# Splitting the first layer's opening modulation, scaling and first v product into low and high feature halves, with a halved weight load

A Trainium2 kernel in raw Bass, reviewed for correctness before it was run.

## The reference

~~~python
import math
import jax, jax.numpy as jnp
from jax import lax
import numpy as np
D_MODEL = 1024
BATCH = 1
SEQ = 256
DEPTH = 2
DEC_BATCH = 8
DEC_SEQ = 4
PAST_LEN = 2048
PAGE_SIZE = 128
A_WIDTH = D_MODEL
A_GROUPS = 8
A_GROUP_DIM = A_WIDTH // A_GROUPS
A_CHUNK = 128
R_HEADS = 4
R_QK_DIM = D_MODEL // R_HEADS
R_V_DIM = 2 * R_QK_DIM
R_QK_WIDTH = R_HEADS * R_QK_DIM
R_V_WIDTH = R_HEADS * R_V_DIM
R_CHUNK = 128
ROPE_BASE = 10000.0
IN_COLS = 2 * A_WIDTH + 2 * R_QK_WIDTH + 2 * R_V_WIDTH + 2 * D_MODEL
N_GROUPS = 4
EXPERTS_PER_GROUP = 8
N_EXPERTS = N_GROUPS * EXPERTS_PER_GROUP
TOP_K = 2
EXPERT_DIM = 256
EPS = 1e-6
kernel_name = "hybrid_gmlp_retention_hmoe_decode_step"
def rmsnorm(x, g):
    xf = x.astype(jnp.float32)
    y = xf * lax.rsqrt(jnp.mean(xf * xf, axis=-1, keepdims=True) + EPS)
    return (y * g.astype(jnp.float32)).astype(x.dtype)
def layernorm(x, g, b):
    xf = x.astype(jnp.float32)
    mu = jnp.mean(xf, axis=-1, keepdims=True)
    var = jnp.mean(jnp.square(xf - mu), axis=-1, keepdims=True)
    y = (xf - mu) * lax.rsqrt(var + EPS) * g.astype(jnp.float32) + b.astype(jnp.float32)
    return y.astype(x.dtype)
def head_groupnorm(y):
    mu = jnp.mean(y, axis=-1, keepdims=True)
    var = jnp.mean(jnp.square(y - mu), axis=-1, keepdims=True)
    return (y - mu) * lax.rsqrt(var + EPS)
def rotary(x, pos):
    half = x.shape[-1] // 2
    inv_freq = jnp.power(ROPE_BASE, -jnp.arange(half, dtype=jnp.float32) / half)
    ang = pos.astype(jnp.float32)[:, None] * inv_freq[None, :]
    cos = jnp.cos(ang)[None, :, None, :]
    sin = jnp.sin(ang)[None, :, None, :]
    xf = x.astype(jnp.float32)
    x1, x2 = xf[..., :half], xf[..., half:]
    return jnp.concatenate([x1 * cos - x2 * sin, x1 * sin + x2 * cos], axis=-1)
def chunk_spatial_gating(u, v, w_s, b_s):
    B, T, _ = v.shape
    t_pad = -(-T // A_CHUNK) * A_CHUNK
    vp = jnp.pad(v, ((0, 0), (0, t_pad - T), (0, 0)))
    n = t_pad // A_CHUNK
    vg = vp.reshape(B, n, A_CHUNK, A_GROUPS, A_GROUP_DIM)
    causal = jnp.tril(jnp.ones((A_CHUNK, A_CHUNK), dtype=bool))
    ws = jnp.where(causal[None], w_s, jnp.zeros_like(w_s))
    mixed = jnp.einsum("gts,bnsgc->bntgc", ws, vg) + b_s.T[None, None, :, :, None]
    mixed = mixed.reshape(B, t_pad, A_WIDTH)[:, :T]
    return u * mixed
def retention(q, k, v, r0, chunk):
    B, T, H, dk = q.shape
    dv = v.shape[-1]
    n = T // chunk
    log_g = jnp.log1p(-jnp.power(2.0, -5.0 - jnp.arange(H, dtype=jnp.float32)))
    idx = jnp.arange(chunk, dtype=jnp.float32)
    diff = idx[:, None] - idx[None, :]
    decay_mask = jnp.where(diff >= 0, jnp.exp(log_g[:, None, None] * jnp.maximum(diff, 0.0)), 0.0)
    xi = jnp.exp(log_g[:, None] * (idx + 1.0))
    zeta = jnp.exp(log_g[:, None] * (chunk - 1.0 - idx))
    chunk_decay = jnp.exp(log_g * chunk)
    def to_chunks(a):
        return a.astype(jnp.float32).reshape(B, n, chunk, H, a.shape[-1]).transpose(1, 0, 3, 2, 4)
    qc, kc, vc = to_chunks(q), to_chunks(k), to_chunks(v)
    def step(r, inp):
        qi, ki, vi = inp
        scores = jnp.einsum("bhtd,bhsd->bhts", qi, ki) * decay_mask[None]
        inner = jnp.einsum("bhts,bhse->bhte", scores, vi)
        cross = jnp.einsum("bhtd,bhde->bhte", qi, r) * xi[None, :, :, None]
        r_new = r * chunk_decay[None, :, None, None] + jnp.einsum("bhsd,bhse->bhde", ki * zeta[None, :, :, None], vi)
        return r_new, inner + cross
    r_final, out = lax.scan(step, r0.astype(jnp.float32), (qc, kc, vc))
    out = out.transpose(1, 0, 3, 2, 4).reshape(B, T, H, dv)
    return out, r_final
def token_mixing(h, pos, r0, p, l):
    B, T, _ = h.shape
    z = h @ p["w_in"][l]
    sizes = [A_WIDTH, A_WIDTH, R_QK_WIDTH, R_QK_WIDTH, R_V_WIDTH, R_V_WIDTH, D_MODEL, D_MODEL]
    u, v, q, k, vr, gr, ga, gb = jnp.split(z, np.cumsum(sizes)[:-1].tolist(), axis=-1)
    u = jax.nn.gelu(u)
    v = layernorm(jax.nn.gelu(v), p["ln_v_g"][l], p["ln_v_b"][l])
    a = chunk_spatial_gating(u, v, p["w_s"][l], p["b_s"][l])
    q = rotary(q.reshape(B, T, R_HEADS, R_QK_DIM), pos)
    k = rotary(k.reshape(B, T, R_HEADS, R_QK_DIM), pos) * (R_QK_DIM ** -0.5)
    vr = vr.reshape(B, T, R_HEADS, R_V_DIM)
    chunk = R_CHUNK if T % R_CHUNK == 0 else T
    y, r_new = retention(q, k, vr, r0, chunk)
    y = head_groupnorm(y).reshape(B, T, R_V_WIDTH).astype(h.dtype)
    b = jax.nn.silu(gr) * y
    merged = jax.nn.sigmoid(ga) * (a @ p["w_a_out"][l]) + jax.nn.sigmoid(gb) * (b @ p["w_b_out"][l])
    return merged @ p["w_o"][l], r_new.astype(r0.dtype), v
def hier_moe(h, p, l):
    B, T, D = h.shape
    N = B * T
    x = h.reshape(N, D)
    g_logits = (x @ p["w_router_group"][l] + p["b_router_group"][l]).astype(jnp.float32)
    g_prob = jax.nn.softmax(g_logits, axis=-1)
    g_w, g_idx = lax.top_k(g_prob, 1)
    e_logits = (x @ p["w_router_expert"][l] + p["b_router_expert"][l]).astype(jnp.float32)
    e_logits = e_logits.reshape(N, N_GROUPS, EXPERTS_PER_GROUP)
    sel = jnp.broadcast_to(g_idx[:, :, None], (N, 1, EXPERTS_PER_GROUP))
    e_in = jnp.take_along_axis(e_logits, sel, axis=1)[:, 0]
    e_val, e_idx = lax.top_k(e_in, TOP_K)
    e_w = jax.nn.softmax(e_val, axis=-1) * g_w
    expert_id = g_idx * EXPERTS_PER_GROUP + e_idx
    combine = jnp.sum(jax.nn.one_hot(expert_id, N_EXPERTS, dtype=jnp.float32) * e_w[..., None], axis=1)
    gate = jnp.einsum("nd,edf->nef", x, p["w_gate"][l])
    up = jnp.einsum("nd,edf->nef", x, p["w_up"][l])
    hid = jax.nn.silu(gate) * up * combine[..., None].astype(x.dtype)
    out = jnp.einsum("nef,efd->nd", hid, p["w_down"][l])
    return out.reshape(B, T, D)
def run_trunk(x, c, pos, r_init, p):
    r_out, v_out = [], []
    silu_c = jax.nn.silu(c)
    for l in range(DEPTH):
        mod = silu_c @ p["w_mod"][l] + p["b_mod"][l]
        sh1, sc1, gt1, sh2, sc2, gt2 = jnp.split(mod[:, None, :], 6, axis=-1)
        h = rmsnorm(x, p["norm1_g"][l]) * (1.0 + sc1) + sh1
        if r_init is None:
            r0 = jnp.zeros((x.shape[0], R_HEADS, R_QK_DIM, R_V_DIM), jnp.float32)
        else:
            r0 = r_init[l]
        mix, r_new, v_rows = token_mixing(h, pos, r0, p, l)
        x = x + gt1 * mix
        h = rmsnorm(x, p["norm2_g"][l]) * (1.0 + sc2) + sh2
        x = x + gt2 * hier_moe(h, p, l)
        r_out.append(r_new)
        v_out.append(v_rows)
    return rmsnorm(x, p["final_g"]), jnp.stack(r_out), jnp.stack(v_out)
def setup_inputs(seed: int = 0) -> dict:
    key = jax.random.key(seed)
    ks = jax.random.split(key, 24)
    nrm = jax.random.normal
    D = D_MODEL
    f32 = jnp.float32
    return {
        "x_prompt": nrm(ks[0], (BATCH, SEQ, D), f32),
        "x_sample": nrm(ks[1], (DEC_BATCH, DEC_SEQ, D), f32),
        "state_ret": 0.05 * nrm(ks[2], (DEPTH, DEC_BATCH, R_HEADS, R_QK_DIM, R_V_DIM), f32),
        "c_prompt": nrm(ks[3], (BATCH, D), f32),
        "c_sample": nrm(ks[4], (DEC_BATCH, D), f32),
        "w_mod": 0.5 * D ** -0.5 * nrm(ks[5], (DEPTH, D, 6 * D), f32),
        "b_mod": 0.02 * nrm(ks[6], (DEPTH, 6 * D), f32),
        "norm1_g": 1.0 + 0.02 * nrm(ks[7], (DEPTH, D), f32),
        "w_in": D ** -0.5 * nrm(ks[8], (DEPTH, D, IN_COLS), f32),
        "ln_v_g": 1.0 + 0.02 * nrm(ks[9], (DEPTH, A_WIDTH), f32),
        "ln_v_b": 0.02 * nrm(ks[10], (DEPTH, A_WIDTH), f32),
        "w_s": A_CHUNK ** -0.5 * nrm(ks[11], (DEPTH, A_GROUPS, A_CHUNK, A_CHUNK), f32),
        "b_s": 1.0 + 0.02 * nrm(ks[12], (DEPTH, A_GROUPS, A_CHUNK), f32),
        "w_a_out": A_WIDTH ** -0.5 * nrm(ks[13], (DEPTH, A_WIDTH, D), f32),
        "w_b_out": R_V_WIDTH ** -0.5 * nrm(ks[14], (DEPTH, R_V_WIDTH, D), f32),
        "w_o": D ** -0.5 * nrm(ks[15], (DEPTH, D, D), f32),
        "norm2_g": 1.0 + 0.02 * nrm(ks[16], (DEPTH, D), f32),
        "w_router_group": D ** -0.5 * nrm(ks[17], (DEPTH, D, N_GROUPS), f32),
        "b_router_group": 0.01 * nrm(ks[18], (DEPTH, N_GROUPS), f32),
        "w_router_expert": D ** -0.5 * nrm(ks[19], (DEPTH, D, N_EXPERTS), f32),
        "b_router_expert": 0.01 * nrm(ks[20], (DEPTH, N_EXPERTS), f32),
        "w_gate": D ** -0.5 * nrm(ks[21], (DEPTH, N_EXPERTS, D, EXPERT_DIM), f32),
        "w_up": D ** -0.5 * nrm(ks[22], (DEPTH, N_EXPERTS, D, EXPERT_DIM), f32),
        "w_down": EXPERT_DIM ** -0.5 * nrm(ks[23], (DEPTH, N_EXPERTS, EXPERT_DIM, D), f32),
        "final_g": 1.0 + 0.02 * nrm(jax.random.fold_in(key, 99), (D,), f32),
    }
def reference(x_prompt, x_sample, state_ret, c_prompt, c_sample, w_mod, b_mod, norm1_g, w_in,
              ln_v_g, ln_v_b, w_s, b_s, w_a_out, w_b_out, w_o, norm2_g, w_router_group,
              b_router_group, w_router_expert, b_router_expert, w_gate, w_up, w_down, final_g):
    p = dict(w_mod=w_mod, b_mod=b_mod, norm1_g=norm1_g, w_in=w_in, ln_v_g=ln_v_g, ln_v_b=ln_v_b,
             w_s=w_s, b_s=b_s, w_a_out=w_a_out, w_b_out=w_b_out, w_o=w_o, norm2_g=norm2_g,
             w_router_group=w_router_group, b_router_group=b_router_group,
             w_router_expert=w_router_expert, b_router_expert=b_router_expert,
             w_gate=w_gate, w_up=w_up, w_down=w_down, final_g=final_g)
    pos_prompt = jnp.arange(x_prompt.shape[1], dtype=jnp.int32)
    pos_sample = PAST_LEN + jnp.arange(x_sample.shape[1], dtype=jnp.int32)
    y_prompt, state_ret_prompt, _ = run_trunk(x_prompt, c_prompt, pos_prompt, None, p)
    y_sample, state_ret_sample, state_chunk_v_sample = run_trunk(x_sample, c_sample, pos_sample, state_ret, p)
    return (y_prompt, y_sample, state_ret_prompt, state_ret_sample, state_chunk_v_sample)
_drawn_inputs = setup_inputs
def setup_inputs(seed=0):
    import zlib
    import numpy as np
    out = dict(_drawn_inputs(seed))
    spreads = {}
    factors = {'ln_v_g': 2.761,
     'ln_v_b': 2.86,
     'b_s': 7.474,
     'norm2_g': 3.329,
     'b_router_group': 8.0,
     'b_router_expert': 6.963,
     'final_g': 2.856}
    for name, (base, spread) in spreads.items():
        noise = np.random.default_rng([zlib.crc32(name.encode()), seed]).standard_normal(out[name].shape)
        drawn = base * np.exp(spread * noise) if base else spread * noise
        out[name] = __import__('jax').numpy.asarray(drawn.astype(out[name].dtype))
    for name, factor in factors.items():
        out[name] = (out[name] * factor).astype(out[name].dtype)
    return out
~~~

## The kernel before

This version passed the check below.

Parts that the change does not touch are left out, as marked.

~~~python
import math
from contextlib import ExitStack
import numpy as np
import concourse.bass as bass
from concourse import mybir
D = 1024
SEQ = 256
DEPTH = 2
NB, NT = 8, 4
NS = NB * NT
TOK = SEQ + NS
PAST = 2048
P = 128
KT = D // P
HEADS, DK, DV = 4, 256, 512
QKW, VW = HEADS * DK, HEADS * DV
GROUPS, PER_GROUP, FE = 4, 8, 256
NE = GROUPS * PER_GROUP
ROWS = 1 + NB
EPS = 1e-6
SLOT = 4096
RING = 4
CAP = 64
OCAP = 128
PACK = 2 * TOK
HEAD = TOK + CAP
TAIL = PACK - HEAD
HGW = PACK + OCAP
PAIRS = NE // 2
NOVER = (2 * TOK) // (CAP + 1)
MODS = 12
SLOT_STEPS = (
    [("mod", i) for i in range(MODS)] + [(kind, i) for kind in ("v", "u", "ga", "a", "q", "k") for i in range(2)]
    + [("vr", i) for i in range(4)] + [("gr", i) for i in range(4)] + [("st", i) for i in range(NB)]
    + [("gb", 0), ("gb", 1)] + [("b", i) for i in range(4)] + [("o", 0), ("o", 1)]
)
SLOT_OF = {s: n for n, s in enumerate(SLOT_STEPS)}
TOKEN_SLOTS = len(SLOT_STEPS)
MOE_SLOTS = NE // 2 * 3
LAYER_SLOTS = TOKEN_SLOTS + MOE_SLOTS
AHEAD = 6
LATE_FINAL = [(2,), (2, 3)]
def layer_steps(l):
    early = [("mod", (0, i)) for i in range(4)] + [("fold", "start"), ("scale", 1), ("affine", 1)] if l == 0 else [("affine", 1)]
    begin = [("rstd", 1)] + early
    gmlp = (
        [("v", 0), ("v", 1), ("u", 0), ("lnfold", 0), ("u", 1), ("lnfold", 1), ("mix", 0), ("mix", 1), ("ga", 0)]
        + [("mix", 2), ("mix", 3)] + [("mixs", j) for j in range(4)]
        + [("ga", 1), ("a", 0), ("a", 1)]
    )
    late = [("mod", (l, i)) for i in (range(4, MODS) if l == 0 else range(AHEAD, 10))]
    columns = [(kind, i) for kind in ("q", "k") for i in range(2)] + [("vr", i) for i in range(4)]
    spread = []
    for n, step in enumerate(columns):
        spread += [step] + late[n:n + 1]
        if n == min(len(late), len(columns) - 1):
            spread += [("fold", "token"), ("scale", 2)]
    retention = (
        [("kts", 0), ("scs", 0), ("kt", 0), ("sc", 0)]
        + [("gr", 0), ("st", 0), ("gr", 1), ("st", 1), ("gr", 2), ("st", 2), ("gr", 3), ("st", 3)]
        + [("r1", 0), ("gb", 0), ("st", 4), ("y", 0), ("f", 0), ("fout", 0), ("kt", 1), ("sc", 1), ("st", 5), ("r1", 1), ("y", 1), ("f", 1), ("fout", 1)]
        + [("kt", 2), ("sc", 2), ("st", 6), ("r1", 2), ("y", 2), ("kt", 3), ("sc", 3), ("st", 7), ("r1", 3), ("y", 3)] + ([] if 3 in LATE_FINAL[l] else [("f", 3), ("fout", 3)])
        + [("ysum", 0), ("gb", 1), ("bts", 0)] + [("bt", i) for i in range(8)]
        + [("b", i) for i in range(4)]
    )
    ahead = [("mod", (1, i)) for i in range(4)] if l == 0 else [("mod", (1, 10)), ("mod", (1, 11)), ("f", 3), ("busy", 6)]
    group = ("fold", "next" if l == 0 else "gate")
    route = (
        [("ssq", 2), ("o", 0), ("o", 1), ahead[0], ("rstd", 2), ahead[1], ("f", 2), ("affine", 2), ("fout", 2), ("logits", 0), ("htok", 0)]
        + [ahead[2]] + ([("busy", 3)] if l == 0 else [("fout", 3)]) + [("place", 0), ahead[3], ("gather", 0), ("offsets", 0), group]
    )
    return begin + gmlp + spread + retention + route
STEPS = [layer_steps(l) for l in range(DEPTH)]
LAST_MODS = [[("mod", (1, i)) for i in range(4, AHEAD)], []]
GROUPS_OF_MODS = {
    (0, "start"): [(0, i) for i in range(4)],
    (0, "token"): [(0, i) for i in range(4, MODS)],
    (1, "token"): [(1, i) for i in range(AHEAD, 10)],
    (1, "gate"): [(1, 10), (1, 11)],
    (0, "next"): [(1, i) for i in range(4)],
    (0, "last"): [(1, i) for i in range(4, AHEAD)],
}
FOLD_OF = {m: (l, name, n) for (l, name), group in GROUPS_OF_MODS.items() for n, m in enumerate(group)}
YBANK = 7
RIDE = P + NS
SEVEN_KINDS = ("u", "ga", "a", "q", "k", "vr", "gr")
SEVEN_TILES = ["m1", "m3", "c11", "m5", "m6", "m7", "m4"]
def seven(step):
    kind, i = step
    return kind in SEVEN_KINDS or kind in ("v", "b") and i >= 1
SEVEN_AT = {s: n for n, s in enumerate((l, s) for l in range(DEPTH) for s in STEPS[l] if seven(s))}
BENT_AT = {s: n for n, s in enumerate((l, s) for l in range(DEPTH) for s in STEPS[l] if seven(s) and s[0] in ("v", "u", "ga", "gr"))}
def tiles_of(step, l):
# ... lines 94 to 98 left out
    if kind in ("u", "ga", "a", "q", "k", "gb", "o"):
        return ["c0", "c1", "c2", "c3"]
    if kind == "mod":
        return ["modp"]
    if kind == "b":
# ... lines 104 to 109 left out
        return ["y1"]
    if kind == "f":
        return ["f0", "f1"]
    if kind == "htok":
        return ["lgt"] + [f"h{j}" for j in range(5)]
    if kind == "place":
        return ["pos", "cnt"]
    if kind == "gather":
        return [f"g{k}" for k in range(KT // 2)] + ["ob"] + [f"g{k}" for k in range(KT // 2, KT)]
    if kind in ("ysum", "offsets", "ssq", "scale", "affine", "fold", "rstd", "busy", "fout"):
        return []
    if kind == "logits":
        return ["lg"]
    return ["t"]
TILES, used = {}, [0] * 8
def use(key, b):
    TILES[key] = (b, used[b])
    used[b] += 1
turn, waiting = 0, None
# ... lines 129 to 134 left out
for _l in range(DEPTH):
    if _l == 0:
        use((0, "ss1"), YBANK)
    for _s in STEPS[_l]:
# ... lines 139 to 142 left out
        for _t in tiles_of(_s, _l):
# ... lines 144 to 147 left out
            turn += 1
        if _s[0] == "mod" or _s[0] == "fold" and waiting is not None and FOLD_OF[waiting[1][1]][0:2] == (_l, _s[1]):
            use_fold(YBANK if _s in (("fold", "next"), ("fold", "gate")) else None)
        if _s[0] == "mod":
# ... lines 152 to 165 left out
LOADS, LAST_TILE = [], {}
for _l in range(DEPTH):
    for _s in STEPS[_l]:
        kind, i = _s
        if kind == "mod":
            LOADS.append((_l, _s))
            LAST_TILE[_l, _s] = (_l, _s, "modp")
        elif _s in SLOT_OF:
            LOADS.append((_l, _s))
            if kind != "st":
                LAST_TILE[_l, _s] = (_l, _s, tiles_of(_s, _l)[-1])
    for _p in range(PAIRS):
        for _q in range(3):
            LOADS.append((_l, ("pair", _p, _q)))
            LAST_TILE[_l, ("pair", _p, _q)] = (_l, ("pair", _p), "gu" if _q < 2 else "y1")
    for _s in LAST_MODS[_l]:
        LOADS.append((_l, _s))
        LAST_TILE[_l, _s] = (_l, _s, "modp")
LOAD_AT = {key: n for n, key in enumerate(LOADS)}
assert len(LOADS) == DEPTH * LAYER_SLOTS
HALVED = [key[1][0] == "pair" for key in LOADS]
REST_TURN = [sum(HALVED[n % RING:n + 1:RING]) for n in range(len(LOADS))]
MOD_TURN = {m: n for n, m in enumerate(key[1][1] for key in LOADS if key[1][0] == "mod")}
STATE_TURN, _stores = {}, [0] * RING
for _key in LOADS:
    if _key[1][0] == "st":
        r = LOAD_AT[_key] % RING
        _stores[r] += 1
        STATE_TURN[_key] = _stores[r]
def row_of(key):
    l, step = key
    if step[0] == "mod":
        m, i = step[1]
        return m * LAYER_SLOTS + SLOT_OF["mod", i]
    if step[0] == "pair":
        return l * LAYER_SLOTS + TOKEN_SLOTS + 3 * step[1] + step[2]
    return l * LAYER_SLOTS + SLOT_OF[step]
CONSTS = {}
# ... lines 204 to 214 left out
CW = _at
CFIRST = P + ROWS + 1
PFIRST = 6 * KT + 2 * KT
PARAMS = {}
# ... lines 219 to 225 left out
PW = _at
def decay(head):
    return math.log1p(-(2.0 ** (-5 - head)))
def constants():
# ... lines 230 to 243 left out
    pos = np.concatenate([np.arange(SEQ), np.tile(PAST + np.arange(NT), NB)]).astype(f)
# ... lines 245 to 277 left out
QK_AT = 0
MERGED_AT = QK_AT + 2 * KT * TOK
VV_AT = MERGED_AT + KT * TOK
SG_AT = VV_AT + 2 * VW + DV
WORK = SG_AT + 2 * VW + DV
TURNS = 6
SUM_BANKS = (6, 7, 2, 3, 4, 5)
VARS = 3 + 2 * HEADS + 1
LN_DONE = 3
B_DONE = 2 * HEADS + 1
NORMS = 2 * DEPTH
SAMPLES = slice(SEQ, TOK)
TTILES = ((0, P), (1, P), (2, NS))
def build(nc, stream, consts, params, x_in, c_in, gfin, y_out, state_out, state_sample_out, v_out):
    f32, i32 = mybir.dt.float32, mybir.dt.int32
    ALU, ACT, AX = mybir.AluOpType, mybir.ActivationFunctionType, mybir.AxisListType
    with ExitStack() as ctx:
        def sb(name, shape, dt=f32):
            return ctx.enter_context(nc.sbuf_tensor(name, shape, dt))
        def sem(name):
            return ctx.enter_context(nc.semaphore(name))
# ... lines 299 to 327 left out
        ps = [ctx.enter_context(nc.psum_tensor(f"ps{b}", [P, 512], f32)) for b in range(8)]
# ... lines 329 to 470 left out
        y_stored = sem("y_stored")
        def bank(key):
            return TILES[key][0]
        def wait_reads(eng, keys, free=None):
# ... lines 475 to 491 left out
        def made(ins, key):
            ins.then_inc(acc_ready[bank(key)], 1)
        def taken(ins, key):
            ins.then_inc(acc_free[bank(key)], 1)
        def xs_of(p):
            return first_xs if p == 0 else xs[p % 2]
        def norm_of(l, n):
            return 2 * l + n - 1
        RIGHT, LEFT = slice(P, TOK), slice(0, P)
# ... lines 501 to 515 left out
            dst = uT if kind == "u" else merged
            return [dst[:, 4 * i + 2 * n:4 * i + 2 * n + 2, t] for t, n in ((RIGHT, 0), (RIGHT, 1), (LEFT, 1), (LEFT, 0))]
        def out_of(l, step, name):
            cols, width = 1 if step[0] == "b" else 2, P if step[0] in ("v", "vr", "gr") else RIDE
            return cut(ps[bank((l, step, name))][:, 0:cols * width], cols, width)
        def tiles(l, step, names):
            return [(l, step, name) for name in names]
        def mod_of(l):
            return mods[:, l, :, :]
        def row(ap, index):
            return ap[bass.ds(index, 1), :, :].rearrange("o p w -> (o p) w")
        block = ctx.enter_context(nc.Block())
        @block.sync
        def _(sp):
            def load(n):
                sp.dma_start(ring[n % RING][:, :], row(stream, row_of(LOADS[n]))).then_inc(slot_loaded[n % RING], 16)
            def load_half(n, half):
                cols = slice(half * SLOT // 2, (half + 1) * SLOT // 2)
                landed = rest_of_slot if half else slot_loaded
                sp.dma_start(ring[n % RING][:, cols], row(stream, row_of(LOADS[n]))[:, cols]).then_inc(landed[n % RING], 16)
            sp.dma_start(cT[:, :, :], c_in).then_inc(c_loaded, 16)
            sp.dma_start(xT[:, :, :], x_in).then_inc(x_loaded, 16)
            sp.dma_start(prm[:, 0:PFIRST], params[0, :, 0:PFIRST]).then_inc(head_loaded, 16)
            sp.dma_start(bias_next[:, :], params[1, :, 0:6 * KT]).then_inc(head_loaded, 16)
            sp.dma_start(cst[:, 0:CFIRST], consts[:, 0:CFIRST]).then_inc(head_loaded, 16)
            for n in range(RING):
                load(n)
            for n in range(RING, len(LOADS)):
                if n == RING + 1:
                    sp.dma_start(cst[:, CFIRST:CW], consts[:, CFIRST:CW]).then_inc(rest_loaded, 16)
                    sp.dma_start(gfs[:, :], gfin).then_inc(rest_loaded, 16)
                    sp.dma_start(prm[:, PFIRST:PW], params[0, :, PFIRST:PW]).then_inc(params_loaded[0], 16)
                before = LOADS[n - RING]
                if before in STATE_TURN:
                    sp.wait_ge(state_stored[n % RING], 16 * STATE_TURN[before])
                elif HALVED[n] and HALVED[n - RING] and before[1][2] < 2:
                    sp.wait_ge(half_read, before[0] * PAIRS + before[1][1] + 1)
                else:
                    wait_made(sp, LAST_TILE[before])
                if HALVED[n]:
                    load_half(n, 0)
                    if HALVED[n - RING] and before[1][2] < 2:
                        wait_made(sp, LAST_TILE[before])
                    load_half(n, 1)
                else:
                    load(n)
            for half in range(4):
                sp.wait_ge(y_ready, 2 * half + 2)
                sp.dma_start(y_out[:, 2 * half:2 * half + 2, :], hT[:, 2 * half:2 * half + 2, :]).then_inc(y_stored, 16)
            sp.wait_ge(y_stored, 64)
            sp.wait_ge(rf_stored, 16 * HEADS * DEPTH)
        @block.gpsimd
        def _(pool):
# ... lines 569 to 571 left out
            def inverse_root(l, n):
# ... lines 573 to 577 left out
                pool.drain()
                pool.tensor_tensor(rstd[:, m:m + 1], rstd[:, m:m + 1], C("half"), ALU.pow).then_inc(rstd_ready, 1)
            for l in range(DEPTH):
                if l > 0:
                    pool.wait_ge(x_ready, (norm_of(l, 1) - 1) * KT + 1)
                    pool.dma_start(prm[:, PFIRST:PW], params[l, :, PFIRST:PW]).then_inc(params_loaded[l], 16)
                pool.wait_ge(params_loaded[l], 16)
# ... lines 585 to 591 left out
                for step in STEPS[l]:
# ... lines 593 to 619 left out
                    elif kind == "o":
                        for f in range(max(1, 4 * i), min(4 * i + 4, KT - 1)):
                            pool.wait_ge(square_ready, norm_of(l, 2) * KT + f + 1)
                            if f > 1:
                                pool.drain()
# ... lines 625 to 648 left out
        def _(pe):
# ... lines 650 to 652 left out
            def transposed(out, in_, ident):
                return mm(out, in_, ident, True, True, is_transpose=True)
            def slot(l, key):
                n = LOAD_AT[l, key]
                pe.wait_ge(slot_loaded[n % RING], 16 * (n // RING + 1))
                return ring[n % RING]
            def wait_rest(l, key):
                n = LOAD_AT[l, key]
                pe.wait_ge(rest_of_slot[n % RING], 16 * REST_TURN[n])
            def ss(m, key, f):
                if f == 0:
                    wait_free(pe, key)
                pe.wait_ge(square_ready, m * KT + f + 1)
                last = mm(ps[bank(key)][:, 0:TOK], ones[:, :], square[2 - (m + 1) % 2][:, f, :], f == 0, f == KT - 1)
                if f == KT - 1:
                    made(last, key)
            def feature_major(l, step, act, k_tiles=KT, cols=4, reads=(), merged_waits=False):
                w = cut(slot(l, step)[:, :], k_tiles, cols * P)
                for c in range(cols):
                    out = wait_free(pe, (l, step, f"c{c}"), reads if c == 0 else ())
                    for k in range(k_tiles):
                        if merged_waits and c == 0 and k in (0, 6):
                            pe.wait_ge(merged_ready, 2 * l + (1 if k == 0 else 2))
                        last = mm(out[:, 0:TOK], w[:, k, c * P:c * P + P], act[:, k, :], k == 0, k == k_tiles - 1)
                    made(last, (l, step, f"c{c}"))
            def token_major(l, step):
                w = cut(slot(l, step)[:, :], KT, 512)
                m = norm_of(l, 1)
                for tt in range(2):
                    out = wait_free(pe, (l, step, f"p{tt}"))
                    for k in range(KT):
                        if step == ("v", 0) and tt == 0:
                            pe.wait_ge(affine_ready, m * KT + k + 1)
                        last = mm(out[:, :], hT[:, k, tt * P:tt * P + P], w[:, k, :], k == 0, k == KT - 1)
                    made(last, (l, step, f"p{tt}"))
                out = wait_free(pe, (l, step, "s"))
                if step == ("v", 0):
                    pe.wait_ge(samples_ready, m + 1)
                for k in range(KT):
                    for j in range(4):
                        last = mm(out[32 * j:32 * j + 32, 0:P], hT[:, k, SAMPLES], w[:, k, j * P:j * P + P],
                                  k == 0, k == KT - 1, skip_group_check=True)
                made(last, (l, step, "s"))
            def token_seven(l, step):
                w = cut(slot(l, step)[:, :], KT, 512)
                n = SEVEN_AT[l, step]
                s1, s4, s2, s3 = sums_h
                out = wait_free(pe, (l, step, "s"))
                for k in range(KT):
                    for j in range(4):
                        last = mm(out[32 * j:32 * j + 32, 0:P], hT[:, k, SAMPLES], w[:, k, j * P:j * P + P],
                                  k == 0, k == KT - 1, skip_group_check=True)
                made(last, (l, step, "s"))
                def product(name, tokens, kh, nh, fresh=True):
                    part = part_of(w, kh, nh)
                    out = wait_free(pe, (l, step, name))
                    for k in range(KT // 2):
                        last = mm(out[:, 0:2 * P], tokens[:, k, 0:P], part[:, k, :], fresh and k == 0, k == KT // 2 - 1, skip_group_check=True)
                    made(last, (l, step, name))
                product("m1", hT[:, 0:KT // 2, RIGHT], 0, 0)
                pe.wait_ge(sums_ready, 3 * l + 1)
                product("m3", s4, 1, 1)
# ... lines 715 to 769 left out
            def gather(keys, four, cols, at):
                for k in range(4 * four, 4 * four + 4):
                    out = wait_free(pe, keys[k % 4]) if at == 0 else ps[bank(keys[k % 4])]
                    for tt in range(2):
                        mm(out[:, at:at + cols.stop - cols.start], htok[:, tt, k * P:k * P + P], psel[:, tt, cols], tt == 0, False, skip_group_check=True)
# ... lines 775 to 788 left out
            for l in range(DEPTH):
                for step in STEPS[l]:
                    kind, i = step
                    if kind == "mod":
                        if l == 0 and step == ("mod", (0, 0)):
                            pe.wait_ge(silu_c_ready, 1)
                            pe.wait_ge(head_loaded, 48)
                        mod_product(l, step)
                    elif kind == "fold":
                        fold_pending((l, i))
                    elif step == ("rstd", 1):
                        if l == 0:
                            for f in range(KT):
                                ss(0, (0, "ss1"), f)
                    elif step == ("rstd", 2):
                        out = wait_free(pe, (l, "ss2"))
                        pe.wait_ge(sum_ready, (l + 1) * (KT - 2))
                        mm(out[:, 0:TOK], ones[:, :], square[2][:, 0, :], True, False)
                        pe.wait_ge(square_ready, norm_of(l, 2) * KT + KT)
                        made(mm(out[:, 0:TOK], ones[:, :], square[2][:, KT - 1, :], False, True), (l, "ss2"))
                    elif step == ("v", 0):
                        token_major(l, step)
                    elif kind in ("v", "vr", "gr"):
                        token_seven(l, step)
                    elif kind in ("u", "ga", "q", "k"):
                        if l == 0 and step == ("u", 0):
                            pe.wait_ge(rest_loaded, 32)
                        feature_seven(l, step, hT, sums_h, 1)
                    elif kind == "gb":
                        feature_major(l, step, hT)
                    elif kind == "a":
                        wait_reads(pe, [(l, (m, n), "t") for m in ("mix", "mixs") for n in range(4)])
# ... lines 821 to 925 left out
                        out = wait_free(pe, (l, step, "t"))
                        tt, q = i // 4, i % 4
                        for c in range(4):
                            last = transposed(out[:, c * P:c * P + P], sg[:, tt, q * DV + c * P:q * DV + c * P + P], C("ident"))
                        made(last, (l, step, "t"))
                    elif kind == "logits":
                        wr = cut(R("wr"), KT, 36)
                        m = norm_of(l, 2)
                        out = wait_free(pe, (l, step, "lg"))
                        pe.wait_ge(samples_ready, m + 1)
                        for k in range(KT):
                            pe.wait_ge(affine_ready, m * KT + k + 1)
                            last = mm(out[0:36, 0:TOK], wr[:, k, :], hT[:, k, :], k == 0, k == KT - 1)
                        made(last, (l, step, "lg"))
                    elif kind == "htok":
                        for j in range(5):
                            if j == 1:
                                out = wait_free(pe, (l, step, "lgt"), [(l, ("logits", 0), "lg")])
                                for tt in range(3):
# ... lines 945 to 947 left out
                            if j < 4:
                                tt, half = j // 2, j % 2
                                for kk in range(4):
                                    last = transposed(out[:, kk * P:kk * P + P], hT[:, 4 * half + kk, tt * P:tt * P + P], C("ident"))
                            else:
                                for half in range(2):
# ... lines 954 to 989 left out
                for p in range(PAIRS):
# ... lines 991 to 1003 left out
                    if p == 0:
# ... lines 1005 to 1012 left out
                        with pe.If(number > 0):
                            wait_reads(pe, tiles(l, pair, [f"g{n}" for n in range(KT // 2)] + ["bc0", "bc1", "bc2"]))
                            with pe.Fori(0, number) as n:
# ... lines 1016 to 1034 left out
                                for ft in range(KT):
                                    if ft >= len(SUM_BANKS):
                                        pe.wait_ge(over_sum_taken, o * KT + (ft - len(SUM_BANKS) + 2))
                                    out = ps[SUM_BANKS[ft % len(SUM_BANKS)]]
                                    mm(out[:, 0:TOK], yslot[:, ft * P:ft * P + P], pt[:, 0, :], True, True).then_inc(over_sum_made, 1)
                            pe.wait_ge(over_sum_taken, (first + number) * KT + 1)
                    if p >= 1:
                        wait_reads(pe, tiles(l, ("pair", p - 1), ("y0", "y1")))
# ... lines 1043 to 1074 left out
        def _(act):
# ... lines 1076 to 1133 left out
            for l in range(DEPTH):
                n_var = 3
                for step in STEPS[l]:
                    kind, i = step
                    if kind == "mod":
                        mod_out(l, step)
                    elif kind == "rstd":
                        if i == 1 and l == 0:
                            for f in range(KT):
                                square_of(0, f)
                        if i == 2 or l == 0:
                            root((l, f"ss{i}"))
                    elif kind == "affine":
                        m = norm_of(l, i)
                        act.wait_ge(scale_ready, m + 1)
                        shift = 0 if i == 1 else 3 * KT
                        for k in range(KT):
                            act.wait_ge(scaled_ready, m * KT + k + 1)
                            apply(hT[:, k, 0:SEQ], hT[:, k, 0:SEQ], ACT.Identity, scale=scaled[:, k, 0:1],
                                  bias=mod_of(l)[:, shift + k, 0:1]).then_inc(affine_ready, 1)
                    elif step == ("v", 1):
                        out = wait_made(act, (l, step, "s"))
                        taken(apply(vns[:, i, :], out[:, 0:P], ACT.Gelu_apprx_tanh), (l, step, "s"))
                        first_partial(l, step)
                        bend(l, step, parts_of(step), ACT.Gelu_apprx_tanh)
                    elif kind == "v":
# ... lines 1160 to 1164 left out
                    elif kind == "u":
                        if l == 0 and i == 0:
                            act.wait_ge(rest_loaded, 32)
                        first_partial(l, step)
# ... lines 1169 to 1201 left out
                    elif kind in ("r1", "y"):
# ... lines 1203 to 1210 left out
                        rows = sg[:, c, i * DV:i * DV + DV]
                        apply(rows, rows, ACT.Copy, scale=rstd[:, n_var % 2:n_var % 2 + 1]).then_inc(b_ready, 1)
                        n_var += 1
                    elif kind == "fout":
# ... lines 1215 to 1221 left out
                    elif kind == "ysum":
# ... lines 1223 to 1226 left out
                        act.wait_ge(rstd_ready, l * VARS + n_var + 1)
                        apply(sgs, sgs, ACT.Copy, scale=rstd[:, n_var % 2:n_var % 2 + 1]).then_inc(b_ready, 1)
                        n_var += 1
                    elif kind == "bts":
# ... lines 1231 to 1269 left out
                for p in range(PAIRS):
# ... lines 1271 to 1273 left out
                    if p == 0:
# ... lines 1275 to 1284 left out
                        with act.If(number > 0):
                            wait_reads(act, tiles(l, pair, [f"g{k}" for k in range(KT // 2)]))
                            with act.Fori(0, number) as n:
# ... lines 1288 to 1291 left out
                                act.wait_ge(over_gu_made, o + 2)
                                silu_gate(ps[2][:, :], over_hid, 4).then_inc(over_hidden, 1)
                                act.wait_ge(over_hidden, o * TURNS + 4)
                                apply(hidT[:, :], ps[3][:, 0:2 * P], ACT.Copy).then_inc(over_hidden, 1)
                                act.wait_ge(over_down_made, o + 2)
                                apply(yslot[:, 0:512], ps[4][:, :], ACT.Copy).then_inc(over_hidden, 1)
                    elif p + 2 < PAIRS:
                        windows(l, p + 2)
# ... lines 1300 to 1316 left out
        def _(dve):
            def settle():
                dve.drain()
            def moments_of(parts, n, l):
# ... lines 1321 to 1324 left out
                settle()
                dve.bn_aggr(moments[:, n % 2, :], stats[:, 0:len(parts), :]).then_inc(var_ready, 1)
            def layer_norm(rows, n, l, gain, offset):
                dve.wait_ge(rstd_ready, l * VARS + n + 1)
                m = n % 2
# ... lines 1330 to 1333 left out
                dve.tensor_tensor(rows, rows, offset, ALU.add).then_inc(ln_ready, 1)
            def by_sequence(ap):
                return ap[:, :, SAMPLES].rearrange("p k (b t) -> p k b t", t=NT)
            def of_rows(ap):
                k = ap.shape[1]
                return ap[:, :, 1:ROWS].rearrange("p k (b o) -> p k b o", o=1).broadcast_to([P, k, NB, NT])
            waiting = []
            def take_mod(group=None):
                if not waiting or group is not None and FOLD_OF[waiting[0][1][1]][0:2] != group:
                    return
                key = (*waiting.pop(), "modt")
                l, i = key[1][1]
                bias = (R("bmod") if l == 0 else bias_next)[:, 4 * i:4 * i + 4].rearrange("p (f o) -> p f o", o=1).broadcast_to([P, 4, ROWS])
                dst = mod_of(l)[:, 4 * i:4 * i + 4, :]
                parts = wait_made(dve, key)[:, :].rearrange("p (c j r) -> p c r j", c=4, j=4)[:, :, 0:ROWS, :]
                taken(dve.tensor_reduce(dst, parts, op=ALU.add, axis=AX.X), key)
                settle()
                dve.tensor_tensor(dst, dst, bias, ALU.add)
                settle()
            def scale(l, n):
                at, gain = (KT, "g1") if n == 1 else (4 * KT, "g2")
                gains = R(gain).rearrange("p (k o) -> p k o", o=1).broadcast_to([P, KT, ROWS])
                dve.scalar_tensor_tensor(scaled[:, :, :], mod_of(l)[:, at:at + KT, :], 1.0, gains, ALU.add, ALU.mult).then_inc(scale_ready, 1)
                settle()
            def invert(key):
                wait_reads(dve, [key])
                dve.reciprocal(rms, rms)
                settle()
            def samples(l, n, part):
                shift = 0 if n == 1 else 3 * KT
                hs = by_sequence(hT[:, :, :])
                if part == 0:
                    each = rms[:, SAMPLES].rearrange("p (o t) -> p o t", o=1).broadcast_to([P, KT, NS])
                    dve.tensor_tensor(hT[:, :, SAMPLES], xT[:, :, SAMPLES], each, ALU.mult)
                elif part == 1:
                    dve.tensor_tensor(hs, hs, of_rows(scaled[:, :, :]), ALU.mult)
                else:
                    dve.tensor_tensor(hs, hs, of_rows(mod_of(l)[:, shift:shift + KT, :]), ALU.add).then_inc(samples_ready, 1)
            def prompt(k):
                dve.tensor_tensor(hT[:, k, 0:SEQ], xT[:, k, 0:SEQ], rms[:, 0:SEQ], ALU.mult).then_inc(scaled_ready, 1)
            def token_sums(act, sums):
                half = act.shape[1] // 2
                s1, s4, s2, s3 = sums
                a11, a12, a21, a22 = act[:, 0:half, RIGHT], act[:, half:2 * half, RIGHT], act[:, 0:half, LEFT], act[:, half:2 * half, LEFT]
                settle()
                dve.tensor_tensor(s1[:, :, 0:P], a21, a22, ALU.add)
                dve.tensor_tensor(s3, a11[:, :, 0:P], a21, ALU.subtract)
# ... lines 1381 to 1386 left out
            def turn_first(l, step):
                n = LOAD_AT[l, step]
                dve.wait_ge(slot_loaded[n % RING], 16 * (n // RING + 1))
                w = weights_of(l, step)
                b11, b12 = part_of(w, 0, 0), part_of(w, 0, 1)
# ... lines 1392 to 1434 left out
            def gated_add(out, gate, f, key, n):
# ... lines 1436 to 1438 left out
                settle()
                dve.tensor_tensor(xT[:, f, SAMPLES], xT[:, f, SAMPLES], part_s, ALU.add).then_inc(x_ready, 1)
            def build_sel(l):
                for cols in (slice(0, HEAD), slice(HEAD, PACK)):
# ... lines 1443 to 1507 left out
            def places(l):
# ... lines 1509 to 1540 left out
                dve.memset(hg[:, :, PACK:HGW], 0.0)
            def offsets(l):
                key = (l, ("gather", 0), "ob")
                out = wait_made(dve, key)
# ... lines 1545 to 1600 left out
            for l in range(DEPTH):
                n_var = 3
                for step in STEPS[l]:
# ... lines 1604 to 1623 left out
                                prompt(k)
                                if k < 3:
                                    settle()
                                    samples(l, i, k)
                            if i == 1:
                                for last in LAST_MODS[l - 1]:
                                    waiting.append((l - 1, last))
                                    take_mod()
                    elif kind == "affine":
                        if l == 0 and i == 1:
                            for part_n in (1, 2):
                                samples(l, i, part_n)
                                settle()
                    elif step == ("v", 0):
                        dve.wait_ge(affine_ready, norm_of(l, 1) * KT + KT)
                        token_sums(hT, sums_h)
                    elif step == ("u", 0):
                        join(l, step, *parts_of(step)[1:])
                    elif step == ("u", 1):
# ... lines 1643 to 1802 left out
                    elif kind == "o":
                        for c in range(4):
                            key = (l, step, f"c{c}")
                            gated_add(wait_made(dve, key), mod_of(l)[:, 2 * KT:3 * KT, :], 4 * i + c, key, norm_of(l, 2))
                    elif kind == "logits":
                        choose(l)
# ... lines 1809 to 1814 left out
                for p in range(PAIRS):
# ... lines 1816 to 1820 left out
                    if p == 0:
# ... lines 1822 to 1824 left out
                        with dve.If(number > 0):
                            dve.tensor_scalar(slotcol[:, :], slotcol[:, :], float(NE * CAP), None, ALU.add)
                            settle()
                            with dve.Fori(0, number) as n:
# ... lines 1829 to 1834 left out
                                dve.wait_ge(over_down_made, o + 2)
                                dve.tensor_copy(yslot[:, 512:1024], ps[5][:, :]).then_inc(over_hidden, 1)
                                for ft in range(KT):
                                    dve.wait_ge(over_sum_made, o * KT + (ft + 1))
                                    out = ps[SUM_BANKS[ft % len(SUM_BANKS)]]
                                    dve.tensor_tensor(hT[:, ft, :], hT[:, ft, :], out[:, 0:TOK], ALU.add).then_inc(over_sum_taken, 1)
                            settle()
                            dve.tensor_copy(slotcol[:, :], C("slotcol"))
# ... lines 1843 to 1869 left out
                for ft in range(KT):
                    key = (l, ("pair", PAIRS - 1), f"c{ft}")
                    gated_add(wait_made(dve, key), gate, ft, key, norm_of(l + 1, 1))
            invert((DEPTH, "ss1"))
            for k in range(KT):
                dve.scalar_tensor_tensor(hT[:, k, :], xT[:, k, :], gfs[:, k:k + 1], rms, ALU.mult, ALU.mult).then_inc(y_ready, 1)
def kernel(**inputs):
    import concourse.bacc as bacc
# ... lines 1878 to 1919 left out
    for ll in range(DEPTH + 1):
# ... lines 1921 to 1934 left out
        put("bss", every(np.tile(a["b_s"][l][:, :NT], (1, NB))))
# ... lines 1936 to 1954 left out
    args = [nc.dram_tensor(n, v.shape, mybir.dt.from_np(v.dtype), kind="ExternalInput").ap() for n, v in arrays.items()]
    args += [nc.dram_tensor(n, s, mybir.dt.from_np(np.dtype(f)), kind="ExternalOutput").ap() for n, s in outs.items()]
# ... lines 1957 to 1970 left out
~~~

## The change

The opening of layer 0 no longer waits for all four modulation products before normalised activations exist. The shift and scale for the low four feature tiles are made first, so the first `v` product can start on its low contraction half (`va` steps) while the modulations for the high half are still being computed. The weight slot of `("v", 0)` is loaded in two halves so that the low half arrives early, and the second half is awaited through `rest_of_slot`. Counts on `scale_ready` and `samples_ready` are raised by one to account for the extra half step.

~~~diff
--- before.py
+++ after.py
@@ -40,9 +40,12 @@
 LAYER_SLOTS = TOKEN_SLOTS + MOE_SLOTS
 AHEAD = 6
 LATE_FINAL = [(2,), (2, 3)]
 def layer_steps(l):
-    early = [("mod", (0, i)) for i in range(4)] + [("fold", "start"), ("scale", 1), ("affine", 1)] if l == 0 else [("affine", 1)]
+    early = (
+        [("mod", (0, 0)), ("mod", (0, 2)), ("fold", "first"), ("scale", "low"), ("affine", "low")]
+        + [("va", "p0"), ("mod", (0, 1)), ("va", "p1"), ("mod", (0, 3)), ("va", "s"), ("fold", "start"), ("scale", "high"), ("affine", "high")]
+    ) if l == 0 else [("affine", 1)]
     begin = [("rstd", 1)] + early
     gmlp = (
         [("v", 0), ("v", 1), ("u", 0), ("lnfold", 0), ("u", 1), ("lnfold", 1), ("mix", 0), ("mix", 1), ("ga", 0)]
         + [("mix", 2), ("mix", 3)] + [("mixs", j) for j in range(4)]
@@ -72,9 +75,10 @@
     return begin + gmlp + spread + retention + route
 STEPS = [layer_steps(l) for l in range(DEPTH)]
 LAST_MODS = [[("mod", (1, i)) for i in range(4, AHEAD)], []]
 GROUPS_OF_MODS = {
-    (0, "start"): [(0, i) for i in range(4)],
+    (0, "first"): [(0, 0), (0, 2)],
+    (0, "start"): [(0, 1), (0, 3)],
     (0, "token"): [(0, i) for i in range(4, MODS)],
     (1, "token"): [(1, i) for i in range(AHEAD, 10)],
     (1, "gate"): [(1, 10), (1, 11)],
     (0, "next"): [(1, i) for i in range(4)],
@@ -115,9 +119,9 @@
     if kind == "place":
         return ["pos", "cnt"]
     if kind == "gather":
         return [f"g{k}" for k in range(KT // 2)] + ["ob"] + [f"g{k}" for k in range(KT // 2, KT)]
-    if kind in ("ysum", "offsets", "ssq", "scale", "affine", "fold", "rstd", "busy", "fout"):
+    if kind in ("va", "ysum", "offsets", "ssq", "scale", "affine", "fold", "rstd", "busy", "fout"):
         return []
     if kind == "logits":
         return ["lg"]
     return ["t"]
@@ -182,9 +186,9 @@
         LOADS.append((_l, _s))
         LAST_TILE[_l, _s] = (_l, _s, "modp")
 LOAD_AT = {key: n for n, key in enumerate(LOADS)}
 assert len(LOADS) == DEPTH * LAYER_SLOTS
-HALVED = [key[1][0] == "pair" for key in LOADS]
+HALVED = [key[1][0] == "pair" or key == (0, ("v", 0)) for key in LOADS]
 REST_TURN = [sum(HALVED[n % RING:n + 1:RING]) for n in range(len(LOADS))]
 MOD_TURN = {m: n for n, m in enumerate(key[1][1] for key in LOADS if key[1][0] == "mod")}
 STATE_TURN, _stores = {}, [0] * RING
 for _key in LOADS:
@@ -521,8 +525,10 @@
         def tiles(l, step, names):
             return [(l, step, name) for name in names]
         def mod_of(l):
             return mods[:, l, :, :]
+        def features_of(n):
+            return {"low": range(KT // 2), "high": range(KT // 2, KT)}.get(n, range(KT))
         def row(ap, index):
             return ap[bass.ds(index, 1), :, :].rearrange("o p w -> (o p) w")
         block = ctx.enter_context(nc.Block())
         @block.sync
@@ -537,12 +543,18 @@
             sp.dma_start(xT[:, :, :], x_in).then_inc(x_loaded, 16)
             sp.dma_start(prm[:, 0:PFIRST], params[0, :, 0:PFIRST]).then_inc(head_loaded, 16)
             sp.dma_start(bias_next[:, :], params[1, :, 0:6 * KT]).then_inc(head_loaded, 16)
             sp.dma_start(cst[:, 0:CFIRST], consts[:, 0:CFIRST]).then_inc(head_loaded, 16)
+            first_v = LOAD_AT[0, ("v", 0)]
             for n in range(RING):
-                load(n)
+                if n == first_v:
+                    load_half(n, 0)
+                else:
+                    load(n)
             for n in range(RING, len(LOADS)):
                 if n == RING + 1:
+                    load_half(first_v, 1)
+                if n == RING + 2:
                     sp.dma_start(cst[:, CFIRST:CW], consts[:, CFIRST:CW]).then_inc(rest_loaded, 16)
                     sp.dma_start(gfs[:, :], gfin).then_inc(rest_loaded, 16)
                     sp.dma_start(prm[:, PFIRST:PW], params[0, :, PFIRST:PW]).then_inc(params_loaded[0], 16)
                 before = LOADS[n - RING]
@@ -674,26 +686,27 @@
                         if merged_waits and c == 0 and k in (0, 6):
                             pe.wait_ge(merged_ready, 2 * l + (1 if k == 0 else 2))
                         last = mm(out[:, 0:TOK], w[:, k, c * P:c * P + P], act[:, k, :], k == 0, k == k_tiles - 1)
                     made(last, (l, step, f"c{c}"))
-            def token_major(l, step):
-                w = cut(slot(l, step)[:, :], KT, 512)
+            def first_v(l, name, ks=range(KT)):
+                key = (l, ("v", 0), name)
+                w = cut(slot(l, ("v", 0))[:, :], KT, 512)
                 m = norm_of(l, 1)
-                for tt in range(2):
-                    out = wait_free(pe, (l, step, f"p{tt}"))
-                    for k in range(KT):
-                        if step == ("v", 0) and tt == 0:
+                out = wait_free(pe, key) if ks.start == 0 else ps[bank(key)]
+                if name == "s":
+                    pe.wait_ge(samples_ready, m + 1 if ks == range(KT // 2) else m + 2)
+                for k in ks:
+                    if name == "s":
+                        for j in range(4):
+                            last = mm(out[32 * j:32 * j + 32, 0:P], hT[:, k, SAMPLES], w[:, k, j * P:j * P + P],
+                                      k == 0, k == KT - 1, skip_group_check=True)
+                    else:
+                        tt = int(name[1])
+                        if tt == 0:
                             pe.wait_ge(affine_ready, m * KT + k + 1)
                         last = mm(out[:, :], hT[:, k, tt * P:tt * P + P], w[:, k, :], k == 0, k == KT - 1)
-                    made(last, (l, step, f"p{tt}"))
-                out = wait_free(pe, (l, step, "s"))
-                if step == ("v", 0):
-                    pe.wait_ge(samples_ready, m + 1)
-                for k in range(KT):
-                    for j in range(4):
-                        last = mm(out[32 * j:32 * j + 32, 0:P], hT[:, k, SAMPLES], w[:, k, j * P:j * P + P],
-                                  k == 0, k == KT - 1, skip_group_check=True)
-                made(last, (l, step, "s"))
+                if ks.stop == KT:
+                    made(last, key)
             def token_seven(l, step):
                 w = cut(slot(l, step)[:, :], KT, 512)
                 n = SEVEN_AT[l, step]
                 s1, s4, s2, s3 = sums_h
@@ -805,10 +818,15 @@
                         pe.wait_ge(sum_ready, (l + 1) * (KT - 2))
                         mm(out[:, 0:TOK], ones[:, :], square[2][:, 0, :], True, False)
                         pe.wait_ge(square_ready, norm_of(l, 2) * KT + KT)
                         made(mm(out[:, 0:TOK], ones[:, :], square[2][:, KT - 1, :], False, True), (l, "ss2"))
+                    elif kind == "va":
+                        first_v(l, i, range(KT // 2))
                     elif step == ("v", 0):
-                        token_major(l, step)
+                        if l == 0:
+                            wait_rest(l, step)
+                        for name in ("p0", "p1", "s"):
+                            first_v(l, name, range(KT // 2 if l == 0 else 0, KT))
                     elif kind in ("v", "vr", "gr"):
                         token_seven(l, step)
                     elif kind in ("u", "ga", "q", "k"):
                         if l == 0 and step == ("u", 0):
@@ -931,9 +949,9 @@
                     elif kind == "logits":
                         wr = cut(R("wr"), KT, 36)
                         m = norm_of(l, 2)
                         out = wait_free(pe, (l, step, "lg"))
-                        pe.wait_ge(samples_ready, m + 1)
+                        pe.wait_ge(samples_ready, m + 2)
                         for k in range(KT):
                             pe.wait_ge(affine_ready, m * KT + k + 1)
                             last = mm(out[0:36, 0:TOK], wr[:, k, :], hT[:, k, :], k == 0, k == KT - 1)
                         made(last, (l, step, "lg"))
@@ -1143,12 +1161,12 @@
                                 square_of(0, f)
                         if i == 2 or l == 0:
                             root((l, f"ss{i}"))
                     elif kind == "affine":
-                        m = norm_of(l, i)
-                        act.wait_ge(scale_ready, m + 1)
-                        shift = 0 if i == 1 else 3 * KT
-                        for k in range(KT):
+                        m = norm_of(l, 2 if i == 2 else 1)
+                        act.wait_ge(scale_ready, m + 1 if i == "low" else m + 2)
+                        shift = 3 * KT if i == 2 else 0
+                        for k in features_of(i):
                             act.wait_ge(scaled_ready, m * KT + k + 1)
                             apply(hT[:, k, 0:SEQ], hT[:, k, 0:SEQ], ACT.Identity, scale=scaled[:, k, 0:1],
                                   bias=mod_of(l)[:, shift + k, 0:1]).then_inc(affine_ready, 1)
                     elif step == ("v", 1):
@@ -1350,26 +1368,28 @@
                 settle()
                 dve.tensor_tensor(dst, dst, bias, ALU.add)
                 settle()
             def scale(l, n):
-                at, gain = (KT, "g1") if n == 1 else (4 * KT, "g2")
-                gains = R(gain).rearrange("p (k o) -> p k o", o=1).broadcast_to([P, KT, ROWS])
-                dve.scalar_tensor_tensor(scaled[:, :, :], mod_of(l)[:, at:at + KT, :], 1.0, gains, ALU.add, ALU.mult).then_inc(scale_ready, 1)
+                ks = features_of(n)
+                at, gain = (4 * KT, "g2") if n == 2 else (KT, "g1")
+                gains = R(gain)[:, ks.start:ks.stop].rearrange("p (k o) -> p k o", o=1).broadcast_to([P, len(ks), ROWS])
+                dve.scalar_tensor_tensor(scaled[:, ks.start:ks.stop, :], mod_of(l)[:, at + ks.start:at + ks.stop, :], 1.0, gains, ALU.add, ALU.mult).then_inc(scale_ready, 1)
                 settle()
             def invert(key):
                 wait_reads(dve, [key])
                 dve.reciprocal(rms, rms)
                 settle()
             def samples(l, n, part):
-                shift = 0 if n == 1 else 3 * KT
-                hs = by_sequence(hT[:, :, :])
+                ks = features_of(n)
+                shift = 3 * KT if n == 2 else 0
+                hs = by_sequence(hT[:, ks.start:ks.stop, :])
                 if part == 0:
                     each = rms[:, SAMPLES].rearrange("p (o t) -> p o t", o=1).broadcast_to([P, KT, NS])
                     dve.tensor_tensor(hT[:, :, SAMPLES], xT[:, :, SAMPLES], each, ALU.mult)
                 elif part == 1:
-                    dve.tensor_tensor(hs, hs, of_rows(scaled[:, :, :]), ALU.mult)
+                    dve.tensor_tensor(hs, hs, of_rows(scaled[:, ks.start:ks.stop, :]), ALU.mult)
                 else:
-                    dve.tensor_tensor(hs, hs, of_rows(mod_of(l)[:, shift:shift + KT, :]), ALU.add).then_inc(samples_ready, 1)
+                    dve.tensor_tensor(hs, hs, of_rows(mod_of(l)[:, shift + ks.start:shift + ks.stop, :]), ALU.add).then_inc(samples_ready, 1)
             def prompt(k):
                 dve.tensor_tensor(hT[:, k, 0:SEQ], xT[:, k, 0:SEQ], rms[:, 0:SEQ], ALU.mult).then_inc(scaled_ready, 1)
             def token_sums(act, sums):
                 half = act.shape[1] // 2
@@ -1629,9 +1649,9 @@
                                 for last in LAST_MODS[l - 1]:
                                     waiting.append((l - 1, last))
                                     take_mod()
                     elif kind == "affine":
-                        if l == 0 and i == 1:
+                        if i in ("low", "high"):
                             for part_n in (1, 2):
                                 samples(l, i, part_n)
                                 settle()
                     elif step == ("v", 0):
~~~

## The check

The check is the build for the chip, then a run in the instruction-level simulator with its race detector on. The run must end, and the outputs must be finite and agree with the reference within bounds. The ways it can end:

A. it passes
B. a data race: two accesses to the same memory (SBUF, PSUM or DRAM) that nothing orders, a PSUM bank conflict among them
C. a semaphore race: a wait that different increments can meet, or an increment or clear that is not ordered with a wait and can change what the wait sees
D. deadlock or hang: instructions wait on each other for ever, whether the build finds the cycle, the simulator stops, or the run times out
E. NaN or inf turns up in an output or on the way
F. wrong values: finite, but they differ from the reference by more than the check allows
G. a read of memory that was never written or still holds another tile's data, or an access out of bounds
H. the build refuses the kernel: no space, an operand or instruction that the hardware rules do not allow, or a check of the builder such as low-precision accumulation
I. the chip stops the program with an error

## The review, before the run

**PSUM banks of the early v tiles.** `va` starts on the tiles of `("v", 0)` before `mod (0,1)` and `mod (0,3)`, although `TILES` gives them numbers later. The allocator's rotation is partly left out. With seven rotating banks, p0, p1 and s land on banks last held by `mod (0,2)` and the folds of mods 0 and 2. All of those are finished before `va`, so there is no circular wait. The half-open accumulation groups sit in their own banks while `mod` products go elsewhere. `k == 0` and `k == KT - 1` still mark first and last.

**`scale_ready`.** Layer 0 gives 2 (low, high), then 3, 4 and 5. ACT waits 1 for low and `m + 2` = 2, 3, 4, 5 for the rest. This is safe.

**`samples_ready`.** Same sequence. `va s` waits 1, layer 0's finish waits 2, logits wait 3, layer 1's v waits 4, the last logits wait 5. This is safe.

**`affine_ready` and `scaled_ready`.** There are still eight of each per norm, in feature order. `first_v` waits `m * KT + k + 1` on p0, and p1 follows on the same engine. This is safe.

**Halves of `hT`, `scaled` and `mods`.** The low slices read by ACT and PE are disjoint from the high slices DVE writes meanwhile. Mod 0 is shift low and mod 2 is scale low, so the fold group `first` covers what low needs.

**The weight ring: least trusted.** From `STEPS`, `LOADS` appends only `mod` steps and steps found in `SLOT_OF`. `("va", "p0")` is not in `SLOT_OF`. The order is therefore mod 0, mod 2, mod 1, mod 3, then `("v", 0)`, so `first_v = LOAD_AT[0, ("v", 0)]` is 4.

With `RING = 4`, the opening loop covers n = 0 to 3, and `if n == first_v: load_half(n, 0)` never fires. Load 4 goes through the main loop instead:
- At n = 4, SP waits for mod 0's tile. `HALVED[4]` is true and `HALVED[0]` is false, so it issues `load_half(n, 0)` and then `load_half(n, 1)`.
- At n = 5, `if n == RING + 1: load_half(first_v, 1)` issues the same second half again, with no wait in between.

Two DMAs now write `ring[0][:, 2048:4096]` at once. Both increment `rest_of_slot[0]` by 16. The Trainium skill's DMA page says two DMAs from one queue are not ordered in their writes, and only a completion semaphore orders them. Nothing here waits for the first, so this is a write-write race even though the bytes are identical.

The reader is no better off. `REST_TURN[4]` is 1, so PE's `wait_rest` asks for 16 while 32 will arrive. Increments from the two DMAs can meet that wait together. After it, PE reads the upper half for `range(KT // 2, KT)` while the duplicate may still be writing. Load 8 into slot 0 waits only for v's `s` tile, so it is not ordered after the duplicate either.

The surplus 16 also persists. Later `wait_rest` calls on slot 0 in the expert pairs can pass one turn early and let PE read the second half before it lands.

The duplicate load would be right if `("v", 0)` stood among the first four loads, but nothing in the load order puts it there.

**Order of detection.** The duplicate is issued straight after the original, well before PE reaches `wait_rest`. Overlapping writes to one buffer are therefore the first event. The ambiguous wait is the second candidate. Extra increments cannot cause a hang where every wait is a `wait_ge`, as here. The data are the same bytes, so values would not be wrong at this point.

**Other checks.** `features_of` handles 1, 2, "low" and "high". The gain and scale slices keep matching shapes. Constants moved to `RING + 2` are still issued before load 6 (`u 0`), and PE and ACT wait for `rest_loaded` there.

Chances: A 4, B 64, C 22, D 4, E 1, F 2, G 1, H 2, I 0.

Forecast: B

## The result

The version failed with a data race.

~~~text
RaceCondition: Single-core race (core 0)
WRITE(ring0) without proper synchronization with prior op WRITE(ring0) that updates rest_of_slot0 to 16, but this WRITE only waited on rest_of_slot0 >= 0. Both are SDMA packets (numbered per (queue, engine) ring, over the whole run, in the order their producers registered them): prior is packets on HWDGE queue of SP (qSPDynamicHW) engines 0,1,2,3,4,5,6,7,8,9,10,11,12,13,14,15 (#10 on engine 0); current is packets on HWDGE queue of SP (qSPDynamicHW) engines 0,1,2,3,4,5,6,7,8,9,10,11,12,13,14,15 (#11 on engine 0): same ring (engine 0), but no packet from #10 up to (not including) #11 carries DMB [cut]
Prior Instruction I-63 :  SP DMACopy out=[dt.float32@ring0_set+2048:[[4096, 128], [1, 2048]]] in=[dt.float32@stream_set+6293504:[[4096, 128], [1, 2048]]] queue=qSPDynamicHW mode=Copy oob_is_err=True cce_op=AluOpType.bypass single_packet=False ant_dge_precooked=True  update:S[rest_of_slot0]+=16
Current Instruction I-64 :  SP DMACopy out=[dt.float32@ring0_set+2048:[[4096, 128], [1, 2048]]] in=[dt.float32@stream_set+6293504:[[4096, 128], [1, 2048]]] queue=qSPDynamicHW mode=Copy oob_is_err=True cce_op=AluOpType.bypass single_packet=False ant_dge_precooked=True  update:S[rest_of_slot0]+=16
~~~

## The repair

A later version passed the same check. Against the failing version:

~~~diff
--- before.py
+++ after.py
@@ -168,19 +168,22 @@
         for _f in range(KT):
             use((_l, ("pair", _p), f"c{_f}"), 5 + (KT * _p + _f) % 3)
 LOADS, LAST_TILE = [], {}
 for _l in range(DEPTH):
     for _s in STEPS[_l]:
         kind, i = _s
         if kind == "mod":
             LOADS.append((_l, _s))
             LAST_TILE[_l, _s] = (_l, _s, "modp")
-        elif _s in SLOT_OF:
+        elif _s == ("va", "p0"):
+            LOADS.append((_l, ("v", 0)))
+            LAST_TILE[_l, ("v", 0)] = (_l, ("v", 0), "s")
+        elif _s in SLOT_OF and (_l, _s) not in LOADS:
             LOADS.append((_l, _s))
             if kind != "st":
                 LAST_TILE[_l, _s] = (_l, _s, tiles_of(_s, _l)[-1])
     for _p in range(PAIRS):
         for _q in range(3):
             LOADS.append((_l, ("pair", _p, _q)))
             LAST_TILE[_l, ("pair", _p, _q)] = (_l, ("pair", _p), "gu" if _q < 2 else "y1")
     for _s in LAST_MODS[_l]:
         LOADS.append((_l, _s))
~~~

## Why

The fault is a disagreement between the load table and the SP code that uses it. From `STEPS`, `LOADS` takes only `mod` steps and steps for which `_s in SLOT_OF` holds. The new `("va", "p0")` step is neither, so it adds no load.

Layer 0 therefore begins with mods (0,0), (0,2), (0,1) and (0,3) as loads 0 to 3. `("v", 0)` comes next, so `first_v` is 4.

The SP code assumes that `first_v` lies in the opening loop, which covers n = 0 to 3. There, `if n == first_v: load_half(n, 0)` never fires, and four whole loads are issued. The order in the main loop is then:

1. At n = 4, SP waits for mod (0,0)'s tile. `HALVED[4]` is true because of the new `key == (0, ("v", 0))`. SP issues `load_half(n, 0)` and then `load_half(n, 1)` into `ring[0]`.
2. At n = 5, `if n == RING + 1:` issues `load_half(first_v, 1)`. This writes the same upper half of `ring[0]` again, with no wait before it.

The message shows exactly this pair. Both instructions write `ring0_set+2048` from `stream_set+6293504` and add 16 to `rest_of_slot0`. A stream row holds 128 × 4096 = 524288 elements, and (6293504 − 2048) / 524288 = 12. Row 12 is `SLOT_OF["v", 0]`, since the twelve mods take rows 0 to 11.

The packet numbers agree too, if each SP DMA makes one packet on engine 0. The five opening DMAs are #0 to #4, the four whole loads #5 to #8, the low half #9, the upper half #10 and the repeat #11.

The second write waited on `rest_of_slot0 >= 0`, which means it did not wait for the first at all. Sharing one queue does not order the two writes.

The repair gives the load its intended place. `elif _s == ("va", "p0"): LOADS.append((_l, ("v", 0)))` puts it after mods (0,0) and (0,2), so `first_v` becomes 2. The opening loop now issues the low half at n = 2. The main loop starts at 4 and never visits 2. The line at `RING + 1` is the only place that loads the upper half.

`rest_of_slot[2]` then gets 16 once for this load, which matches `REST_TURN[2]` = 1. The duplicate is gone, so this is a cure and not a silencing.

The other two changes keep the table consistent. `(_l, _s) not in LOADS` stops the later `("v", 0)` step from adding a second entry, which `assert len(LOADS) == DEPTH * LAYER_SLOTS` would refuse. The explicit `LAST_TILE` entry replaces the one that the skipped branch would have set, so load 6 into slot 2 still waits for v's `s` tile.

The move also makes loads follow the PE's order of use: mod, mod, `va`, mod, mod.

The split of `scale`, `samples`, `affine` and `first_v` into halves, and the raised waits on `scale_ready` and `samples_ready`, have no part in the fault. They are unchanged in the version that passed.

The evidence does not settle what would have come next without the race stop. The surplus 16 leaves `rest_of_slot[0]` one turn ahead of `REST_TURN` for the rest of the kernel. Whether that would have shown as a semaphore race or as stale weights was not run.

## On a chip

The repeated write carries the same bytes, so by itself it would leave the same values unless it landed after load 8 had begun to refill the slot. The surplus 16 could do harm: later `wait_rest` calls on slot 0 can pass before the upper half has landed, so the tensor engine may multiply with old weights, depending on timing. This rests on the code's counts and on the Trainium skill's DMA page ("DMA: Bandwidth & Descriptors"), by which only the full completion count shows that data has landed; it was not run.

## The review in hindsight

The review named the fault and the letter. The deciding step was to build `LOADS` by hand instead of trusting the name `first_v`: "`("va", "p0")` is not in `SLOT_OF`", hence index 4 against `RING = 4`. From there it walked n = 4 and n = 5 and found the same `load_half(…, 1)` issued twice. The tool reported that very pair of writes on `ring0`.

It also ranked the candidates soundly. The overlapping writes come before PE reaches `wait_rest`, so the buffer race precedes any ambiguous wait.

One passage claims more than the printed code carries. "With seven rotating banks, p0, p1 and s land on banks last held by `mod (0,2)` and the folds of mods 0 and 2" depends on allocator lines that are left out above. Its conclusion, that `va` meets no circular wait, agrees with the later version, which passed with the same steps.

## What to carry to other kernels

When a table of loads is derived from a list of steps and a new step begins to use a load earlier, list the first entries of the table with their indices and compare them with the order of use. When a transfer is split and its second part is issued at a fixed place, check that no general loop also issues that part. Count the increments of the completion semaphore against its waits. Two DMAs that write the same bytes of a buffer from one queue still need a wait between them, even when they carry the same data.
